# A change to a kernel

A Trainium2 kernel in Tile. Each change is traced through the code before it is run; then its result is given, and at the end why.

## The inputs

From the reference program:

~~~python
D_MODEL = 1024
BATCH = 1
SEQ = 256
DEPTH = 1
CHUNK = 64
N_META = 16
D_MIX = D_MODEL
A_WIDTH = D_MIX // 2
A_HEAD_DIM = 64
A_HEADS = A_WIDTH // (2 * A_HEAD_DIM)
B_WIDTH = D_MIX - A_WIDTH
B_KEY_DIM = 128
B_VAL_DIM = 128
B_HEADS = B_WIDTH // B_VAL_DIM
ROPE_THETA = 10000.0
Q_BLOCK = 128
A_QK = A_HEADS * 2 * A_HEAD_DIM
A_V = A_HEADS * 2 * A_HEAD_DIM
B_QF = B_HEADS * B_KEY_DIM
B_IG = B_HEADS * B_VAL_DIM
IN_SPLITS = (A_QK, A_QK, A_V, B_QF, B_QF, B_IG, B_IG)
D_IN = A_QK * 2 + A_V + B_QF * 2 + B_IG * 2
N_EXPERTS = 32
TOP_K = 4
D_EXPERT = D_MODEL
SWIGLU_ALPHA = 1.702
SWIGLU_LIMIT = 7.0
EXPERT_BLOCK = 256
DEEPNORM_ALPHA = (2 * DEPTH) ** 0.25
DEEPNORM_BETA = (8 * DEPTH) ** -0.25
LN_EPS = 1e-5
RMS_EPS = 1e-5
kernel_name = 'hybrid_diffattn_hgrn2_moe_block'
_drawn_inputs = setup_inputs
def setup_inputs(seed: int = 0) -> dict:
    key = jax.random.key(seed)
    ks = jax.random.split(key, 24)
    f32 = jnp.float32
    nrm = lambda k, s: jax.random.normal(k, s, f32)
    return {
        'x': nrm(ks[0], (BATCH, SEQ, D_MODEL)),
        'meta_tokens': nrm(ks[1], (N_META, D_MODEL)),
        'ln_emb_g': 1.0 + 0.02 * nrm(ks[2], (D_MODEL,)),
        'ln_emb_b': 0.02 * nrm(ks[3], (D_MODEL,)),
        'w_in': nrm(ks[4], (DEPTH, D_MODEL, D_IN)) * D_MODEL ** -0.5,
        'lambda_q1': 0.1 * nrm(ks[5], (DEPTH, A_HEAD_DIM)),
        'lambda_k1': 0.1 * nrm(ks[6], (DEPTH, A_HEAD_DIM)),
        'lambda_q2': 0.1 * nrm(ks[7], (DEPTH, A_HEAD_DIM)),
        'lambda_k2': 0.1 * nrm(ks[8], (DEPTH, A_HEAD_DIM)),
        'subln_g': 1.0 + 0.02 * nrm(ks[9], (DEPTH, 2 * A_HEAD_DIM)),
        'hgrn_lb_table': 0.5 * nrm(ks[10], (DEPTH + 1, B_QF)),
        'hgrn_norm_g': 1.0 + 0.02 * nrm(ks[11], (DEPTH, B_VAL_DIM)),
        'w_out': nrm(ks[12], (DEPTH, D_MIX, D_MODEL)) * (D_MIX ** -0.5) * DEEPNORM_BETA,
        'ln1_g': 1.0 + 0.02 * nrm(ks[13], (DEPTH, D_MODEL)),
        'ln1_b': 0.02 * nrm(ks[14], (DEPTH, D_MODEL)),
        'w_router': nrm(ks[15], (DEPTH, D_MODEL, N_EXPERTS)) * D_MODEL ** -0.5,
        'b_router': 0.01 * nrm(ks[16], (DEPTH, N_EXPERTS)),
        'w_gate_up': nrm(ks[17], (DEPTH, N_EXPERTS, D_MODEL, 2 * D_EXPERT)) * D_MODEL ** -0.5,
        'b_gate_up': 0.01 * nrm(ks[18], (DEPTH, N_EXPERTS, 2 * D_EXPERT)),
        'w_down': nrm(ks[19], (DEPTH, N_EXPERTS, D_EXPERT, D_MODEL)) * (D_EXPERT ** -0.5) * DEEPNORM_BETA,
        'b_down': 0.01 * nrm(ks[20], (DEPTH, N_EXPERTS, D_MODEL)),
        'ln2_g': 1.0 + 0.02 * nrm(ks[21], (DEPTH, D_MODEL)),
        'ln2_b': 0.02 * nrm(ks[22], (DEPTH, D_MODEL)),
    }
def setup_inputs(seed=0):
    import zlib
    import numpy as np
    out = dict(_drawn_inputs(seed))
    spreads = {}
    factors = {'lambda_q1': 8.0,
     'subln_g': 3.368,
     'hgrn_lb_table': 2.848,
     'hgrn_norm_g': 4.573,
     'b_router': 3.047,
     'b_gate_up': 8.0,
     'b_down': 8.0,
     'ln2_g': 2.745,
     'ln2_b': 2.828}
    for name, (base, spread) in spreads.items():
        noise = np.random.default_rng([zlib.crc32(name.encode()), seed]).standard_normal(out[name].shape)
        drawn = base * np.exp(spread * noise) if base else spread * noise
        out[name] = jnp.asarray(drawn.astype(out[name].dtype))
    for name, factor in factors.items():
        out[name] = (out[name] * factor).astype(out[name].dtype)
    return out
~~~

## The kernel

This version passes the check below. Parts that the changes do not touch are left out, as marked.

~~~python
import math
from contextlib import ExitStack
import numpy as np
import concourse.bacc as bacc
import concourse.bass as bass
import concourse.tile as tile
from concourse import mybir
from concourse.bass_utils import run_bass_kernel_spmd
F32 = mybir.dt.float32
F32R = mybir.dt.float32r
I32 = mybir.dt.int32
U32 = mybir.dt.uint32
AF = mybir.ActivationFunctionType
OP = mybir.AluOpType
PSUM = mybir.MemoryType.PSUM if hasattr(mybir, "MemoryType") else bass.MemoryType.PSUM
P = 128
D = 1024
T = 256
NM = 16
L = T + NM
NE = 32
SL = 64
KT = D // P
ALPHA = 2.0 ** 0.25
LAM0 = 0.8 - 0.6 * math.exp(0.0)
EPS = 1e-5
RING, RAW, SPL, T1, T4 = 6, 4, 3, 10, 4
PIECES = ([j for m in range(4) for j in (16 + m, 12 + m)] + [20, 21, 22, 23, 24, 25, 26, 27]
          + [j for m in range(4) for j in (m, 4 + m)] + [8, 9, 10, 11])
HEADS = [4, 5, 6, 7, 0, 1, 2, 3]
C_ID, C_TRI, C_ONE, C_IOTA, C_IOTA1 = 0, 128, 256, 384, 416
C_KC = C_IOTA1 + 256
C_KR, C_GRP, C_CAP = C_KC + 2, C_KC + 2 + NE, C_KC + 6 + NE
NC_CONST = C_CAP + NE
E_ROT, E_AVG, E_COS = 0, 128, 256
E_SIN, E_MSK = E_COS + L, E_COS + 2 * L
NC_MIX = E_MSK + 5 * 64
V_EG, V_EB, V_SUB, V_HN, V_LB, V_LAM, V_G1, V_B1 = 0, 8, 16, 17, 18, 26, 30, 38
NC_VEC, NC_VEC0 = 46, 16
STEPS = """
# ... lines 41 to 72 left out
NS = 2
UNITS = [(0, 1), (30, 31), (28, 29), (26, 27), (2,), (24, 25), (22, 23), (3,), (20, 21), (18, 19), (4,), (16, 17),
# ... lines 75 to 111 left out
def build(ctx, tc, x, meta, consts_d, mixc_d, vecs_d, rows_d, win_d, wout_d, wr_d, br_d, bgu_d, bdn_d, wexp_d, out):
    nc = tc.nc
    cpool = ctx.enter_context(tc.tile_pool(name="cpool", bufs=1))
    small = ctx.enter_context(tc.tile_pool(name="small", bufs=2))
    ps = ctx.enter_context(tc.tile_pool(name="ps", bufs=2, space=bass.MemoryType.PSUM))
# ... lines 117 to 119 left out
    wpool = wst.enter_context(tc.tile_pool(name="wpool", bufs=1, side="right"))
    rawst = ExitStack()
    pool = rawst.enter_context(tc.tile_pool(name="pro", bufs=1, side="right"))
    ring = ctx.enter_context(tc.tile_pool(name="ring", bufs=RING))
    def slot(name):
        return ring.tile([P, 4096], F32, name=name, tag="w")
    c4, c1, c2, c3 = (slot("c%d" % i) for i in range(4))
    def bank(tag):
        return ps.tile([P, 512], F32, name="ps_" + tag, tag=tag, bufs=4 if tag == "s" else 2)
    def t1(name, shape=(P, L), dt=F32):
        return cpool.tile(list(shape), dt, name=name, tag="t1", bufs=T1)
    def t4(name, shape=(P, D), dt=F32):
        return cpool.tile(list(shape), dt, name=name, tag="t4", bufs=T4)
    h = cpool.tile([P, 2, D], F32, name="h")
    con = cpool.tile([P, NC_CONST], F32, name="con")
    vec = cpool.tile([P, NC_VEC], F32, name="vec")
    mixc = pool.tile([P, NC_MIX], F32, name="mixc")
# ... lines 137 to 139 left out
    def fetch(i):
        t = pool.tile([P, 1024], F32, name="wraw", tag="raw", bufs=RAW)
        nc.sync.dma_start(t, win_d[i] if i < 28 else wout_d[i - 28])
        wraw[i] = t
    parts = {}
    def split(i):
        raw = wraw.pop(i)
        hi = wpool.tile([P, 1024], F32R, name="whi", tag="hi", bufs=SPL)
        lo = wpool.tile([P, 1024], F32R, name="wlo", tag="lo", bufs=SPL)
        nc.scalar.copy(hi, raw)
        eng = nc.gpsimd if i < 3 or i % 2 else nc.vector
        eng.tensor_tensor(lo, raw, hi.bitcast(F32), op=OP.subtract)
        parts[i] = (hi, lo)
        if i + RAW < 36:
            fetch(i + RAW)
    epst = cpool.tile([P, 1], F32, name="epst")
    nc.vector.memset(epst, EPS)
    warm = small.tile([P, 1], F32, name="warm", bufs=1)
# ... lines 158 to 168 left out
    wr = cpool.tile([P, KT, NE], F32, name="wr")
    br = cpool.tile([1, NE], F32, name="br")
    brb = cpool.tile([P, NE], F32, name="brb")
    bgu = cpool.tile([P, 512], F32, name="bgu")
# ... lines 173 to 176 left out
    def row_bcast(r, name):
        t = t4(name)
        nc.sync.dma_start(t, bass.AP(tensor=rows_d.tensor, offset=rows_d.offset + r * D, ap=[[0, P], [1, D]]))
        return t
    def ln_stats(src, n, nm):
        st = small.tile([P, 2, 6], F32, name="st_" + nm, tag="st", bufs=3)
        for c in range(2):
            nc.vector.bn_stats(st[:n, c, :], src[:, c * 512:(c + 1) * 512])
        mv = small.tile([P, 2], F32, name="mv_" + nm, tag="mv", bufs=3)
        nc.vector.bn_aggr(mv[:n], st[:n])
        sd = small.tile([P, 1], F32, name="sd_" + nm, tag="sd", bufs=3)
        nc.scalar.activation(sd[:n], mv[:n, 1:2], AF.Sqrt, bias=epst[:n], scale=1.0)
        rs = small.tile([P, 1], F32, name="rs_" + nm, tag="rs", bufs=3)
        nc.vector.reciprocal(rs[:n], sd[:n])
        return mv[:n, 0:1], rs[:n]
    hH = c1[:, 0:KT * L].bitcast(F32R).rearrange("p (k t) -> p k t", k=KT)
    hL7 = pool.tile([P, L], F32R, name="hL7")
    hL = [c1[:, (KT + k) * L:(KT + k + 1) * L].bitcast(F32R) for k in range(KT - 1)] + [hL7]
    for i in range(2):
        split(i)
    tb = [bank(t) for t in ("pj", "pj", "g", "g", "s", "s", "s", "s")]
    for src, n, c0 in ((hm[:, :], NM, 0), (h[:, 0, :], P, NM), (h[:, 1, :], P, NM + P)):
        mu, rs = ln_stats(src, n, "e")
# ... lines 200 to 208 left out
    lb = cpool.tile([P, 4], F32, name="lb")
    olb = cpool.tile([P, 4], F32, name="olb")
    nlam = cpool.tile([P, 1], F32, name="nlam")
    sub8 = cpool.tile([P, 1], F32, name="sub8")
    def bounds():
        nc.sync.dma_start(vec[:, NC_VEC0:], vecs_d[:, NC_VEC0:])
        lbd = small.tile([P, 4], F32, name="lbd", bufs=1)
        nc.vector.tensor_tensor(lbd, vec[:, V_LB:V_LB + 4], vec[:, V_LB + 4:V_LB + 8], op=OP.subtract)
        nc.scalar.activation(lb, lbd, AF.Sigmoid)
        nc.vector.tensor_scalar(olb, lb, -1.0, 1.0, op0=OP.mult, op1=OP.add)
        nc.vector.tensor_scalar(sub8, vec[:, V_SUB:V_SUB + 1], 1.0 - LAM0, None, op0=OP.mult)
    def lam():
        lp = small.tile([64, 2], F32, name="lp", bufs=1)
        nc.vector.tensor_tensor(lp, vec[0:64, V_LAM:V_LAM + 2], vec[0:64, V_LAM + 2:V_LAM + 4], op=OP.mult)
        b = bank("g")
        nc.tensor.matmul(b[:, 0:2], ones[0:64, :], lp, start=True, stop=True)
        le = small.tile([P, 2], F32, name="le", bufs=1)
        nc.scalar.activation(le, b[:, 0:2], AF.Exp)
        nc.vector.scalar_tensor_tensor(nlam, le[:, 1:2], -LAM0, le[:, 0:1], op0=OP.add, op1=OP.subtract)
# ... lines 228 to 244 left out
    def residual():
        eg, eb = row_bcast(0, "eg"), row_bcast(1, "eb")
        rows["g1"], rows["b1"] = row_bcast(2, "g1"), row_bcast(3, "b1")
        for a in range(2):
            nc.gpsimd.tensor_tensor(h[:, a, :], h[:, a, :], eg, op=OP.mult)
            nc.gpsimd.tensor_tensor(h[:, a, :], h[:, a, :], eb, op=OP.add)
    rc, rings = [0], []
    def chunk(src, parts=1):
# ... lines 253 to 255 left out
        if i == RING + 1:
            t = cpool.tile([P, 4096], F32, name="wchunk", tag="yacc")
        elif j < RING:
            t = ring.tile([P, 4096], F32, name="wchunk", tag="w")
        else:
            t = rings[0 if j == RING else 1].tile([P, 4096], F32, name="wchunk", tag="w")
# ... lines 262 to 265 left out
    def project(i, n, post):
        whi, wlo = parts.pop(i)
        b = bank("pj")
        for k in range(KT):
            ks = slice(k * P, (k + 1) * P)
            for j, (w, v) in enumerate(((whi, hH[:, k]), (whi, hL[k]), (wlo, hH[:, k]))):
                nc.tensor.matmul(b[:, 0:n], w[:, ks], v[:, L - n:L], start=(k == 0 and j == 0),
                                 stop=(k == KT - 1 and j == 2))
        post(b[:, 0:n])
    def part(c, o, n, rows=P):
        return c[0:rows, o:o + n]
# ... lines 277 to 279 left out
    Tns = [part(c3, 3584, 512), pool.tile([P, 256], F32, name="Tn1")]
    Tmns = [pool.tile([P, 32], F32, name="Tmn%d" % i) for i in range(2)]
    Tm = pool.tile([P, 4, NM], F32, name="Tm")
    Km = pool.tile([P, 4, NM], F32, name="Km")
# ... lines 284 to 286 left out
    vmt = pool.tile([NM, 512], F32, name="vm")
# ... lines 288 to 297 left out
    def take(bufs, key):
        turn[key] = turn.get(key, -1) + 1
        return bufs[turn[key] % len(bufs)]
    yHL = cpool.tile([P, 2, 8, T], F32R, name="yHL", tag="yacc")
    yH, yL = yHL[:, 0], yHL[:, 1]
    def post_f(m):
        def post(b):
            s, s2 = t1("sgf"), t1("sgn")
            nc.scalar.activation(s, b, AF.Sigmoid)
            nc.scalar.activation(s2, b, AF.Sigmoid, scale=-1.0)
            lo, hi = olb[:, m:m + 1], lb[:, m:m + 1]
            nc.vector.tensor_scalar(Tm[:, m, :], s[:, 0:NM], lo, hi, op0=OP.mult, op1=OP.add)
            nc.vector.tensor_scalar(Tx[:, m, :], s[:, NM:L], lo, hi, op0=OP.mult, op1=OP.add)
            nc.vector.tensor_scalar(Km[:, m, :], s2[:, 0:NM], lo, None, op0=OP.mult)
            nc.vector.tensor_scalar(Kx[:, m, :], s2[:, NM:L], lo, None, op0=OP.mult)
        return post
    def post_q(m):
        def post(b):
            s = t1("sgq")
            nc.scalar.activation(s[:, 0:T], b, AF.Sigmoid)
            nc.vector.scalar_tensor_tensor(Qx[:, m, :], b, float(P) ** -0.5, s[:, 0:T], op0=OP.mult, op1=OP.mult)
        return post
    def post_g(m):
        def post(b):
            s = t1("sgg")
            nc.scalar.activation(s[:, 0:T], b, AF.Sigmoid)
            nc.vector.tensor_tensor(sg[:, m, :], b, s[:, 0:T], op=OP.mult)
        return post
    st = {}
    def hg_diag():
        for c in range(2):
            b = bank("s")
            for j in range(4):
                i = c * 4 + j
                nc.tensor.matmul(b[:, j * P:(j + 1) * P], Kx[:, i // 2, (i % 2) * P:(i % 2 + 1) * P],
                                 Qx[:, i // 2, (i % 2) * P:(i % 2 + 1) * P], start=True, stop=True)
            nc.vector.tensor_tensor(ATd.rearrange("p h a t -> p (h a) t")[:, c * 4:(c + 1) * 4, :],
                                    b.rearrange("p (i t) -> p i t", t=P),
                                    ident[:, None, :].to_broadcast([P, 4, P]), op=OP.mult)
        nc.vector.tensor_tensor(Qf, Qf, Tf, op=OP.mult)
        st["T"], st["Tm"] = Tf, Tm.rearrange("p h t -> p (h t)")
# ... lines 339 to 382 left out
    def hg_meta():
        for c in range(2):
            b = bank("s")
            for j in range(2):
                nc.tensor.matmul(b[0:NM, j * T:(j + 1) * T], Km[:, 2 * c + j, :], Qx[:, 2 * c + j, :],
                                 start=True, stop=True)
            nc.scalar.copy(ATm[:, 2 * c:2 * c + 2, :].rearrange("p h t -> p (h t)"), b[0:NM])
    def post_v(nm, m):
        def post(b):
            s = take(vts, "vt")
            nc.scalar.copy(s, b)
            vals[nm, m] = s
        return post
    def v_turn(nm, m):
        vx, vm = vals[nm]
        s = vals.pop((nm, m))
        c = bank("g")
        nc.tensor.transpose(c[0:NM, 0:P], s[:, 0:NM], ident)
        for a in range(2):
            nc.tensor.transpose(c[:, P + a * P:2 * P + a * P], s[:, NM + a * P:NM + (a + 1) * P], ident)
        nc.vector.tensor_copy(vm[:, m * P:(m + 1) * P], c[0:NM, 0:P])
        nc.vector.tensor_copy(vx[:, :, m * P:(m + 1) * P], c[:, P:3 * P].rearrange("p (a t) -> p a t", a=2))
    rp = {}
    def post_r(key, n):
        def post(b):
            s = take(rss, "rs")
            nc.scalar.copy(s[:, 0:n], b)
            rp[key] = s
        return post
    def rope(key, dst, m, n):
        s = rp.pop(key)
        c = bank("g")
        nc.tensor.matmul(c[:, 0:n], mixc[:, E_ROT:E_ROT + P], s[:, 0:n], start=True, stop=True)
        t = t1("rt")
        nc.vector.tensor_tensor(t[:, 0:n], c[:, 0:n], mixc[:, E_SIN + L - n:E_SIN + L], op=OP.mult)
        nc.gpsimd.tensor_tensor(s[:, 0:n], s[:, 0:n], mixc[:, E_COS + L - n:E_COS + L], op=OP.mult)
        nc.vector.tensor_tensor(dst[:, m, :], s[:, 0:n], t[:, 0:n], op=OP.add)
    os = {}
    def square(row, o):
        sq = t1("sq")
        nc.scalar.activation(sq[:, 0:T], o, AF.Square)
        os[row] = (o, sq)
    def fin(row):
# ... lines 426 to 438 left out
        nc.vector.tensor_tensor(yL[:, row, :], y, yH[:, row, :].bitcast(F32), op=OP.subtract)
    aT = {}
    def scores(hh, a):
        nk = NM + P * (a + 1)
# ... lines 443 to 446 left out
        mx = small.tile([P, 2], F32, name="mx", bufs=3)
# ... lines 448 to 452 left out
        z = small.tile([P, 2], F32, name="z", bufs=3)
# ... lines 454 to 459 left out
        nc.vector.scalar_tensor_tensor(p[:, 0, 0:nk], p[:, 0, 0:nk], z[:, 0:1], p[:, 1, 0:nk],
                                       op0=OP.mult, op1=OP.add)
        aT[hh, a] = p
    def a_turn(hh, a):
        p = aT.pop((hh, a))
        if a == 0:
            aT[hh] = (take(aTms, "aTm"), take(aT0s, "aT0"))
        aTm, aT0 = aT[hh]
        c = bank("g")
        nc.tensor.transpose(c[0:NM, 0:P], p[:, 0, 0:NM], ident)
        for s in range(a + 1):
            nc.tensor.transpose(c[:, (s + 1) * P:(s + 2) * P], p[:, 0, NM + s * P:NM + (s + 1) * P], ident)
        nc.scalar.copy(aTm[:, a * P:(a + 1) * P], c[0:NM, 0:P])
        nc.scalar.copy(aT0[:, a * P:(2 * a + 1) * P], c[:, P:(a + 2) * P])
    def out_a(hh):
        aTm, aT0 = aT.pop(hh)
        va, vam = vals["a"]
        o = bank("s")[:, 0:T]
        hs = slice(hh * P, (hh + 1) * P)
        nc.tensor.matmul(o, vam[:, hs], aTm, start=True, stop=False)
        nc.tensor.matmul(o, va[:, 0, hs], aT0[:, 0:T], start=False, stop=False)
        nc.tensor.matmul(o[:, P:T], va[:, 1, hs], aT0[:, T:T + P], start=False, stop=True)
        square(hh, o)
    def out_b(hh):
        vb, vbm = vals["b"]
        o = bank("s")[:, 0:T]
        hs = slice(hh * P, (hh + 1) * P)
        nc.tensor.matmul(o, vbm[:, hs], ATm[:, hh, :], start=True, stop=False)
        nc.tensor.matmul(o[:, 0:P], vb[:, 0, hs], ATd[:, hh, 0, :], start=False, stop=False)
        nc.tensor.matmul(o[:, P:T], vb[:, 0, hs], ATx[:, hh, :], start=False, stop=False)
        nc.tensor.matmul(o[:, P:T], vb[:, 1, hs], ATd[:, hh, 1, :], start=False, stop=True)
        square(4 + hh, o)
    posts = []
    for m in range(4):
        posts += [(L, post_f(m)), (T, post_q(m))]
    posts += [(L, post_v("b", m)) for m in range(4)]
    posts += [(T, post_g(m)) for m in range(4)]
    for m in range(4):
        posts += [(T, post_r(("q", m), T)), (L, post_r(("k", m), L))]
    posts += [(L, post_v("a", m)) for m in range(4)]
    pre, mix = [], []
    def prefetch(n):
        for _ in range(n):
            pre.append(chunk(wexp_d[len(pre)]))
    def begin(a):
        mix.append([bank("s" if a else "pj") for _ in range(2)])
    def mixin(a, n):
        k = HEADS[n]
        whi, wlo = parts[28 + n]
        for c in range(2):
            cs = slice(c * 512, (c + 1) * 512)
            for j in range(3):
                y = (yL if j == 1 else yH)[:, k]
                nc.tensor.matmul(mix[a][c], y[:, a * P:(a + 1) * P], (wlo if j == 2 else whi)[:, cs],
                                 start=(n == 0 and j == 0), stop=(n == KT - 1 and j == 2))
    def close():
        rawst.close()
        rings.append(ctx.enter_context(tc.tile_pool(name="ring2", bufs=1)))
    do = dict(project=lambda i: project(i, *posts[i]), split=split, prefetch=prefetch, fold=router_fold, residual=residual,
              diagonal=hg_diag, lam=lam, level=hg_level, meta=hg_meta, out_a=out_a, out_b=out_b, norm=fin, scores=scores,
              turn=a_turn, values_a=lambda m: v_turn("a", m), values_b=lambda m: v_turn("b", m), begin=begin, mix=mixin,
              rope_q=lambda m: rope(("q", m), qT, m, T), rope_k=lambda m: rope(("k", m), kT, m, L), close=close)
    bounds()
    split(2)
    for step in STEPS.strip().replace("\n", ",").split(","):
        name, *args = step.split()
        do[name](*map(int, args))
    wst.close()
    rings.append(ctx.enter_context(tc.tile_pool(name="ring3", bufs=2, side="right")))
    prefetch(3)
    msk = cpool.tile([P, 2, NE], F32, name="msk")
    gat = cpool.tile([P, 2, NE], F32, name="gat")
    psm = cpool.tile([P, 2, NE], F32, name="psm")
    hTs, mus = {}, {}
    def total1(a):
        ha = h[:, a, :]
        for c in range(2):
            cs = slice(c * 512, (c + 1) * 512)
            nc.vector.scalar_tensor_tensor(ha[:, cs], ha[:, cs], ALPHA, mix[a][c], op0=OP.mult, op1=OP.add)
        mus[a] = ln_stats(ha, P, "l1")
    def turn1(a):
        hTs[a] = t4("h1T", (P, KT, P))
        for c in range(2):
            b = bank("s")
            for k in range(4):
                nc.tensor.transpose(b[:, k * P:(k + 1) * P], h[:, a, (c * 4 + k) * P:(c * 4 + k + 1) * P], ident)
            nc.scalar.copy(hTs[a][:, c * 4:c * 4 + 4, :], b.rearrange("p (k t) -> p k t", t=P))
    lg = bank("g").rearrange("p (a q e) -> p a q e", a=2, q=8)
    def logits(a):
        for k in range(KT):
            nc.tensor.matmul(lg[:, a, 0:4, :], hTs[a][:, k, :], wr[:, k, None, :].to_broadcast([P, 4, NE]),
                             start=(k == 0), stop=(k == KT - 1))
    ls = small.tile([P, 2, NE], F32, name="lgs", bufs=1)
    m8 = small.tile([P, 2, 8], F32, name="m8", bufs=1)
    def choose(a):
        nc.vector.scalar_tensor_tensor(ls[:, a, :], lg[:, a, 0, :], mus[a][1], brb, op0=OP.mult, op1=OP.add)
        i8 = small.tile([P, 8], U32, name="i8")
        nc.vector.max(m8[:, a, :], ls[:, a, :])
        nc.vector.max_index(i8, m8[:, a, :], ls[:, a, :])
        f8 = small.tile([P, 8], F32, name="f8")
        nc.vector.tensor_copy(f8, i8)
        eq = small.tile([P, 4, NE], F32, name="eq", bufs=1)
        nc.vector.tensor_tensor(eq, con[:, None, C_IOTA:C_IOTA + NE].to_broadcast([P, 4, NE]),
                                f8[:, 0:4][:, :, None].to_broadcast([P, 4, NE]), op=OP.is_equal)
        nc.vector.tensor_reduce(msk[:, a, :], eq.rearrange("p j e -> p e j"), axis=mybir.AxisListType.X, op=OP.add)
    cn = bank("g")[:, 0:2 * NE].rearrange("p (a e) -> p a e", a=2)
    def position(a):
        nc.tensor.matmul(cn[:, a, :], con[:, C_TRI:C_TRI + P], msk[:, a, :], start=True, stop=(a == 0))
        if a:
            nc.tensor.matmul(cn[:, a, :], ones, msk[:, 0, :], start=False, stop=True)
        nc.vector.scalar_tensor_tensor(psm[:, a, :], cn[:, a, :], 1.0, msk[:, a, :], op0=OP.add, op1=OP.mult)
    g1, b1 = rows["g1"], rows["b1"]
    def affine(a):
        mu, rs = mus[a]
        ha = h[:, a, :]
        nmr = small.tile([P, 1], F32, name="nmr")
        nc.vector.scalar_tensor_tensor(nmr, mu, -1.0, rs, op0=OP.mult, op1=OP.mult)
        c0 = 512 if a else 0
        if a:
            nc.vector.scalar_tensor_tensor(ha[:, 0:c0], ha[:, 0:c0], mu, g1[:, 0:c0], op0=OP.subtract, op1=OP.mult)
            nc.vector.scalar_tensor_tensor(ha[:, 0:c0], ha[:, 0:c0], rs, b1[:, 0:c0], op0=OP.mult, op1=OP.add)
        nc.scalar.activation(ha[:, c0:], ha[:, c0:], AF.Identity, bias=nmr, scale=rs)
        nc.gpsimd.tensor_tensor(ha[:, c0:], ha[:, c0:], g1[:, c0:], op=OP.mult)
        nc.gpsimd.tensor_tensor(ha[:, c0:], ha[:, c0:], b1[:, c0:], op=OP.add)
    def weigh(a):
        nm = small.tile([P, 1], F32, name="nm")
        nc.vector.tensor_scalar(nm, m8[:, a, 0:1], -1.0, None, op0=OP.mult)
        ex = small.tile([P, NE], F32, name="ex")
        nc.scalar.activation(ex, ls[:, a, :], AF.Exp, bias=nm, scale=1.0)
        e4 = small.tile([P, 4], F32, name="e4")
        zz = small.tile([P, 1], F32, name="zz")
        nc.scalar.activation(e4, m8[:, a, 0:4], AF.Exp, bias=nm, scale=1.0, accum_out=zz)
        nc.vector.reciprocal(zz, zz)
        nc.vector.scalar_tensor_tensor(gat[:, a, :], ex, zz, msk[:, a, :], op0=OP.mult, op1=OP.mult)
    def hot(pc, n, base=0):
        w = P // n
        G = t1("G", (P, 2, n, w))
        nc.vector.tensor_tensor(G, con[:, None, None, C_IOTA1 + base:C_IOTA1 + base + w].to_broadcast([P, 2, n, w]),
                                pc[:, :, :, None].to_broadcast([P, 2, n, w]), op=OP.is_equal)
        return G
    def hot1(G, pc, n, a):
        w = P // n
        nc.vector.tensor_tensor(G[:, a], con[:, None, C_IOTA1:C_IOTA1 + w].to_broadcast([P, n, w]),
                                pc[:, a, :][:, :, None].to_broadcast([P, n, w]), op=OP.is_equal)
    def gather(G, amid=None):
        XT = t4("XT", (P, KT, P))
        bs = [bank("s") for _ in range(2)]
        for a in range(2):
            if a and amid:
                amid()
            for k in range(KT):
                nc.tensor.matmul(bs[k // 4][:, k % 4 * P:(k % 4 + 1) * P], h[:, a, k * P:(k + 1) * P],
                                 G[:, a].rearrange("p n w -> p (n w)"), start=(a == 0 and k % 4 == 0),
                                 stop=(a == 1 and k % 4 == 3))
        for c in range(2):
            (nc.vector.tensor_copy if c else nc.scalar.copy)(XT[:, c * 4:(c + 1) * 4, :],
                                                             bs[c].rearrange("p (k s) -> p k s", s=P))
        return XT
    def gated(G, gc, n):
        Gg = t1("Gg", (P, 2, n, P // n))
        nc.vector.tensor_tensor(Gg, G, gc[:, :, :, None].to_broadcast([P, 2, n, P // n]), op=OP.mult)
        return Gg
    def turned(Gg):
        cb = bank("g")
        for a in range(2):
            nc.tensor.transpose(cb[:, a * P:(a + 1) * P], Gg[:, a].rearrange("p n w -> p (n w)"), ident)
        C = t1("C", (P, 2, P))
        nc.vector.tensor_copy(C, cb[:, 0:T].rearrange("p (a t) -> p a t", a=2))
        return C
    def swiglu(gu):
        g = t1("g", (P, 256))
        up = t1("up", (P, 256))
        sgm = t1("sgm", (P, 256))
        nc.vector.tensor_scalar(g, gu[:, 0:256], 7.0, None, op0=OP.min)
        nc.scalar.activation(sgm, g, AF.Sigmoid, scale=1.702)
        nc.vector.tensor_scalar(up, gu[:, 256:512], 7.0, -7.0, op0=OP.min, op1=OP.max)
        nc.vector.scalar_tensor_tensor(up, up, 1.0, g, op0=OP.add, op1=OP.mult)
        nc.vector.tensor_tensor(up, up, sgm, op=OP.mult)
        return up
    def act_turn(up):
        tr = bank("g")
        for c in range(2):
            nc.tensor.transpose(tr[:, c * P:(c + 1) * P], up[:, c * P:(c + 1) * P], ident)
        at = t1("at", (P, 2, P))
        nc.vector.tensor_copy(at, tr[:, 0:256].rearrange("p (c s) -> p c s", c=2))
        return at
    def expert64(X, Y, u, w, sel, amid=()):
        def then(p):
            for q, f in amid:
                if p == q:
                    f()
        def gate_up(pp, half=None):
            gu = bank("pj")
            for ab in range(2):
                nc.tensor.matmul(gu[ab * 64:(ab + 1) * 64, :], sel(pp * 2 + ab).to_broadcast([P, SL]), bgu,
                                 start=True, stop=False)
            for kh in range(2):
                wv = w(pp * 2 + kh).rearrange("p (k c) -> p k c", k=4)
                for k in range(4):
                    for ab in range(2):
                        nc.tensor.matmul(gu[ab * 64:(ab + 1) * 64, :], X[:, kh * 4 + k, u * SL:(u + 1) * SL],
                                         wv[:, k, ab * 512:(ab + 1) * 512], start=False, stop=(kh == 1 and k == 3))
                if half and kh == 0:
                    half()
                then(pp * 2 + kh)
            return swiglu(gu)
        def down(c):
            wv = w(4 + c).rearrange("p (f c) -> p f c", f=KT)
            for f in range(KT):
                if f == 4 and c == 0:
                    aTs.append(act_turn(ups[1]))
                for ab in range(2):
                    nc.tensor.matmul(dn[ab * 64:(ab + 1) * 64, c * 256:(c + 1) * 256],
                                     aTs[f // 4][:, f % 2, f // 2 % 2 * 64:f // 2 % 2 * 64 + 64],
                                     wv[:, f, ab * 256:(ab + 1) * 256], start=(f == 0), stop=(f == KT - 1))
            for ab in range(2):
                (nc.vector.tensor_copy if ab else nc.scalar.copy)(
                    Y[u * 64:(u + 1) * 64, c * 512 + ab * 256:c * 512 + (ab + 1) * 256],
                    dn[ab * 64:(ab + 1) * 64, c * 256:(c + 1) * 256])
        ups = [gate_up(0)]
        aTs = []
        ups.append(gate_up(1, lambda: aTs.append(act_turn(ups[0]))))
        then(4)
        dn = bank("g")
        down(0)
        then(5)
        down(1)
    def expert128(X, Y, w, sel, amid=()):
        def then(p):
            for q, f in amid:
                if p == q:
                    f()
        def gate_up(pp):
            gus = [bank("s" if pp else "pj") for _ in range(2)]
            for ab in range(2):
                nc.tensor.matmul(gus[ab], sel(pp * 2 + ab).to_broadcast([P, P]), bgu, start=True, stop=False)
            for kh in range(2):
                wv = w(pp * 2 + kh).rearrange("p (k c) -> p k c", k=4)
                for ab in range(2):
                    for k in range(4):
                        nc.tensor.matmul(gus[ab], X[:, kh * 4 + k, :], wv[:, k, ab * 512:(ab + 1) * 512],
                                         start=False, stop=(kh == 1 and k == 3))
                then(pp * 2 + kh)
            return [swiglu(g) for g in gus]
        def down(c):
            wv = w(4 + c).rearrange("p (f c) -> p f c", f=KT)
            for f in range(KT):
                if f == 4 and c == 0:
                    aT.extend(act_turn(v) for v in ups[2:4])
                nc.tensor.matmul(dn[c], aT[f // 2][:, f % 2, :], wv[:, f, :], start=(f == 0), stop=(f == KT - 1))
            (nc.vector.tensor_copy if c else nc.scalar.copy)(Y[:, c * 512:(c + 1) * 512], dn[c])
        ups = gate_up(0)
        ups += gate_up(1)
        aT = [act_turn(v) for v in ups[0:2]]
        then(4)
        dn = [bank("pj") for _ in range(2)]
        down(0)
        then(5)
        down(1)
    def spread(q):
        row = late["both"][:, 2 + q, :]
        for c in range(2):
            b = bank("s")
            nc.tensor.matmul(b, ones[0:1, :], row[0:1, c * 512:(c + 1) * 512], start=True, stop=True)
            nc.scalar.copy(row[:, c * 512:(c + 1) * 512], b)
    def combine(C, Y):
        acc = late["both"]
        for a in range(2):
            for c in range(2):
                cs = slice(c * 512, (c + 1) * 512)
                o = bank("s")
                nc.tensor.matmul(o, C[:, a, :], Y[:, cs], start=True, stop=True)
                nc.vector.tensor_tensor(acc[:, a, cs], acc[:, a, cs], o, op=OP.add)
    def dynamic(e6, parts=1):
        return lambda i: chunk(wexp_d[bass.ds(e6 + i, 1)].rearrange("a p c -> p (a c)"), parts if i > 2 else 1)
    def weights(r, parts=1):
        if r < NS:
            return lambda i: pre[r * 6 + i] if r * 6 + i < len(pre) else chunk(wexp_d[r * 6 + i])
        return dynamic(nc.sync.value_load(ordi[0:1, r:r + 1], min_val=0, max_val=(NE - 1) * 6), parts)
    perm = small.tile([P, NE], F32, name="perm", bufs=1)
    cc = small.tile([P, 1], F32, name="cc", bufs=1)
    ordi = cpool.tile([1, 65], I32, name="ordi")
    sels = cpool.tile([P, 4, NE], F32, name="sels")
    psms = cpool.tile([P, 2, NE], F32, name="psms")
    gats = cpool.tile([P, 2, NE], F32, name="gats")
    gatx = cpool.tile([P, 2, NE], F32, name="gatx")
    def ranks():
        b = bank("g")
        for a in range(2):
            for q in range(4):
                nc.tensor.matmul(b[q * NE:(q + 1) * NE, 0:1], msk[:, a, :], ones[:, 0:1], start=(a == 0), stop=(a == 1))
        for a in range(2):
            nc.tensor.matmul(b[:, NE:2 * NE], ones, msk[:, a, :], start=(a == 0), stop=(a == 1))
        nc.vector.tensor_copy(cc, b[:, 0:1])
        kc = small.tile([P, 1], F32, name="kc", bufs=1)
        nc.vector.scalar_tensor_tensor(kc, cc, float(NE), con[:, C_KC:C_KC + 1], op0=OP.mult, op1=OP.add)
        kr = small.tile([P, NE], F32, name="kr", bufs=1)
        nc.vector.scalar_tensor_tensor(kr, b[:, NE:2 * NE], float(NE), con[:, C_KR:C_KR + NE], op0=OP.mult, op1=OP.add)
        rk = small.tile([P, 1], F32, name="rk", bufs=1)
        nc.vector.tensor_scalar(kr, kr, kc, 0.0, op0=OP.is_gt, op1=OP.add, accum_out=rk)
        nc.vector.tensor_scalar(perm, con[:, C_IOTA:C_IOTA + NE], rk, None, op0=OP.is_equal)
    def places():
        b = bank("g")
        nc.tensor.matmul(b[0:1, 0:NE], con[0:NE, C_KC + 1:C_KC + 2], perm[0:NE, :], start=True, stop=True)
        nc.tensor.matmul(b[0:1, NE:2 * NE], cc[0:NE, :], perm[0:NE, :], start=True, stop=True)
        ordf = small.tile([1, 65], F32, name="ordf", bufs=1)
        nc.vector.tensor_copy(ordf[:, 0:NE], b[0:1, 0:NE])
        nc.vector.tensor_tensor(ordf[:, NE:2 * NE], b[0:1, NE:2 * NE], con[0:1, C_CAP:C_CAP + NE], op=OP.is_gt)
        nc.vector.tensor_reduce(ordf[:, 64:65], ordf[:, NE:2 * NE], axis=mybir.AxisListType.X, op=OP.max)
        nc.vector.tensor_copy(ordi, ordf)
    late = {}
    def gates_turn():
        late["bdn"] = t4("bdn", (NE, D))
        nc.scalar.dma_start(late["bdn"], bdn_d)
        late["gT"] = gT = t1("gT", (NE, T))
        for a in range(2):
            gt = bank("g")
            nc.tensor.transpose(gt[0:NE, 0:P], gat[:, a, :], ident)
            nc.scalar.copy(gT[:, a * P:(a + 1) * P], gt[0:NE, 0:P])
    def places_turn():
        late["pT"] = pT = t1("pT", (NE, 2, P))
        for a in range(2):
            b = bank("g")
            nc.tensor.transpose(b[0:NE, 0:P], psm[:, a, :], ident)
            nc.scalar.copy(pT[:, a, :], b[0:NE, 0:P])
    def sort():
        pT, gT = late.pop("pT"), late["gT"]
        for q in range(4):
            nc.vector.tensor_scalar(sels[:, q, :], perm, con[:, C_GRP + q:C_GRP + q + 1], None, op0=OP.mult)
        for a in range(2):
            b = bank("g")
            nc.tensor.matmul(b[:, 0:NE], pT[:, a, :], perm[0:NE, :], start=True, stop=True)
            nc.tensor.matmul(b[:, NE:2 * NE], gT[:, a * P:(a + 1) * P], perm[0:NE, :], start=True, stop=True)
            nc.vector.tensor_copy(psms[:, a, :], b[:, 0:NE])
            nc.vector.tensor_copy(gats[:, a, :], b[:, NE:2 * NE])
        nc.vector.tensor_tensor(gatx, psms, con[:, None, C_CAP:C_CAP + NE].to_broadcast([P, 2, NE]), op=OP.is_gt)
        nc.vector.tensor_tensor(gatx, gatx, gats, op=OP.mult)
    def begin_acc():
        late["both"] = cpool.tile([P, 4, D], F32, name="acc", tag="yacc")
        for q in range(2):
            nc.scalar.dma_start(late["both"][0:1, 2 + q, :], rows_d[4 + q:5 + q, :])
        acc, bdn, gT = late["both"], late.pop("bdn"), late.pop("gT")
        for a in range(2):
            for c in range(2):
                cs = slice(c * 512, (c + 1) * 512)
                b = bank("s")
                nc.tensor.matmul(b, gT[:, a * P:(a + 1) * P], bdn[:, cs], start=True, stop=True)
                nc.vector.scalar_tensor_tensor(acc[:, a, cs], h[:, a, cs], ALPHA, b, op0=OP.mult, op1=OP.add)
    total1(0)
    turn1(0)
    mixin(1, KT - 1)
    logits(0)
    total1(1)
    turn1(1)
    choose(0)
    affine(0)
    logits(1)
    position(0)
    choose(1)
    affine(1)
    G = t1("G", (P, 2, 2, SL))
    hot1(G, psm[:, :, 0:2], 2, 0)
    XT = gather(G, lambda: (position(1), hot1(G, psm[:, :, 0:2], 2, 1)))
    ranks()
    total, Cs, Ys, Gs = {}, {}, {}, {}
    coming = {0: XT}
    def one_hots(i):
        us = slice(UNITS[i][0], UNITS[i][0] + len(UNITS[i]))
        Gs[i] = hot(psms[:, :, us], len(UNITS[i]))
        coming[i] = gather(Gs[i])
    def slot_gates(i):
        us = slice(UNITS[i][0], UNITS[i][0] + len(UNITS[i]))
        Cs[i] = turned(gated(Gs[i], gats[:, :, us], len(UNITS[i])))
    def weigh_first():
        for a in range(2):
            weigh(a)
        Gs[0] = gated(G, gat[:, :, 0:2], 2)
    def turn_first():
        gates_turn()
        Cs[0] = turned(Gs[0])
    def begin_total():
        for a in range(2):
            total[a] = [bank("s") for _ in range(2)]
            for c in range(2):
                nc.tensor.matmul(total[a][c], ident, late["both"][:, a, c * 512:(c + 1) * 512], start=True, stop=False)
    end = len(UNITS) - 1
    for i, unit in enumerate(UNITS):
        XT = coming.pop(i)
        Ys[i] = t4("Y")
        for u, r in enumerate(unit):
            amid = []
            if u == 0 and i:
                amid.append((4, lambda: combine(Cs.pop(i - 1), Ys.pop(i - 1))))
            if u and i == end:
                amid.append((4, begin_total))
            if i in (end - 2, end - 1) and u == len(unit) - 1:
                amid.append((3, lambda: spread(i - end + 2)))
            if i == 0:
                amid += ([(0, places), (0, weigh_first), (1, turn_first), (2, places_turn), (3, sort)] if u == 0 else
                         [(2, begin_acc)])
            if u == len(unit) - 1 and i < end:
                amid += [(4, lambda: one_hots(i + 1)), (5, lambda: slot_gates(i + 1))]
            if i == 0:
                sel = lambda q: ident[:, q * NE + r:q * NE + r + 1]
            else:
                sel = lambda q: sels[:, q, r:r + 1]
            if len(unit) == 2:
                expert64(XT, Ys[i], u, weights(r, 4 if i == end and u else 1), sel, amid)
            else:
                expert128(XT, Ys[i], weights(r), sel, amid)
    for a in range(2):
        for c in range(2):
            nc.tensor.matmul(total[a][c], Cs[end][:, a, :], Ys[end][:, c * 512:(c + 1) * 512], start=False, stop=True)
    ov = out.rearrange("(a p) d -> p a d", p=P)
    acc = late["both"]
    def finish(src):
        g2, b2 = acc[:, 2, :], acc[:, 3, :]
        for a in range(2):
            res = t4("res")
            st = small.tile([P, 2, 6], F32, name="st_l2", tag="st", bufs=3)
            for c in range(2):
                nc.vector.bn_stats(st[:, c, :], src(a, c))
            mv = small.tile([P, 2], F32, name="mv_l2", tag="mv", bufs=3)
            nc.vector.bn_aggr(mv, st)
            rs = small.tile([P, 1], F32, name="rs_l2", tag="rs", bufs=3)
            nc.scalar.activation(rs, mv[:, 1:2], AF.Sqrt, bias=epst, scale=1.0)
            nc.vector.reciprocal(rs, rs)
            nmr = small.tile([P, 1], F32, name="nmr_l2", tag="nmr")
            nc.vector.scalar_tensor_tensor(nmr, mv[:, 0:1], -1.0, rs, op0=OP.mult, op1=OP.mult)
            f0, f1 = res[:, 0:512], res[:, 512:1024]
            nc.scalar.activation(f0, src(a, 0), AF.Identity, bias=nmr, scale=rs)
            (nc.vector if a else nc.gpsimd).tensor_tensor(f0, f0, g2[:, 0:512], op=OP.mult)
            nc.vector.scalar_tensor_tensor(f1, src(a, 1), mv[:, 0:1], g2[:, 512:1024], op0=OP.subtract, op1=OP.mult)
            nc.vector.scalar_tensor_tensor(f1, f1, rs, b2[:, 512:1024], op0=OP.mult, op1=OP.add)
            (nc.vector if a else nc.gpsimd).tensor_tensor(f0, f0, b2[:, 0:512], op=OP.add)
            for c, f in ((0, f0), (1, f1)):
                (nc.scalar if c else nc.sync).dma_start(ov[:, a, c * 512:(c + 1) * 512], f)
    finish(lambda a, c: total[a][c])
    for a in range(2):
        for c in range(2):
            nc.scalar.copy(acc[:, a, c * 512:(c + 1) * 512], total[a][c])
    order.close()
    anyv = nc.values_load(ordi[0:1, 64:65], min_val=0, max_val=1)
    with tc.If(anyv > 0):
        with tc.For_i(0, NE, 1) as r:
            ovr = nc.values_load(ordi[0:1, bass.ds(r + NE, 1)], min_val=0, max_val=1)
            with tc.If(ovr > 0):
                pc = small.tile([P, 2, 1], F32, name="pc", bufs=1)
                gc = small.tile([P, 2, 1], F32, name="gc", bufs=1)
                sc = small.tile([P, 4, 1], F32, name="sc", bufs=1)
                nc.vector.tensor_copy(pc, psms[:, :, bass.ds(r, 1)])
                nc.vector.tensor_copy(gc, gatx[:, :, bass.ds(r, 1)])
                nc.vector.tensor_copy(sc, sels[:, :, bass.ds(r, 1)])
                e6 = nc.sync.value_load(ordi[0:1, bass.ds(r, 1)], min_val=0, max_val=(NE - 1) * 6)
                for base in (0, P):
                    G = hot(pc, 1, base)
                    XT = gather(G)
                    C = turned(gated(G, gc, 1))
                    Y = t4("Y")
# ... lines 919 to 948 left out
def kernel(**inputs):
    nc = bacc.Bacc("TRN2", target_bir_lowering=False, num_devices=1)
    arrays, args = {}, []
    for name, a in layouts(inputs).items():
        a = np.ascontiguousarray(a)
        arrays["in_" + name] = a
        args.append(nc.dram_tensor("in_" + name, a.shape, mybir.dt.from_np(a.dtype), kind="ExternalInput").ap())
    out = nc.dram_tensor("out_0", (T, D), F32, kind="ExternalOutput").ap()
    with tile.TileContext(nc) as tc, ExitStack() as ctx:
        build(ctx, tc, *args, out)
    r = run_bass_kernel_spmd(nc, [arrays], core_ids=[0])
    return r.results[0]["out_0"].reshape(1, T, D)
~~~

## The check

Each version is built for the chip and then run in the instruction-level simulator with its race detector on. The run must end, and the outputs must be finite and agree with the reference within bounds. A version can fail by a data race, a semaphore race, a deadlock, NaN or inf, wrong values, a read of memory that it has not written, or a refusal by the build. The simulator fills memory that was never written with NaN and refuses most reads of bytes that still belong to an earlier tile. Tile gives a tile its slot at its first write; tiles of one tag take their slots in the order in which the code first writes them, while other ready work may be reordered; a deadlock over slots is found when the kernel is built. The race detector takes semaphore waits and drains, with what follows from them, as order. Queue order serves between TensorE's matmuls and transposes, except in the row-tile case below; on another engine it does not order a compute instruction's write after an earlier compute instruction's read, whatever the distance. It also counts as data races, when nothing orders them, two engines on one PSUM bank and 32-partition quadrant, reads included; two matmuls from different row tiles of one tiling mode into one bank and quadrant; and two Pool instructions in which different Q7 cores both read or both write the same 16 partitions, the cores being counted from each operand's start partition. A wait on an engine's compute instruction covers its earlier compute instructions. Most reads of SBUF or PSUM bytes last written under another tensor's name are refused, padding included.

## Change 1, to the kernel above

~~~diff
--- before.py
+++ after.py
@@ -666,21 +666,20 @@
         def down(c):
             wv = w(4 + c).rearrange("p (f c) -> p f c", f=KT)
             for f in range(KT):
-                if f == 4 and c == 0:
-                    aTs.append(act_turn(ups[1]))
                 for ab in range(2):
-                    nc.tensor.matmul(dn[ab * 64:(ab + 1) * 64, c * 256:(c + 1) * 256],
+                    nc.tensor.matmul(dn[c][ab * 64:(ab + 1) * 64, 0:256],
                                      aTs[f // 4][:, f % 2, f // 2 % 2 * 64:f // 2 % 2 * 64 + 64],
                                      wv[:, f, ab * 256:(ab + 1) * 256], start=(f == 0), stop=(f == KT - 1))
             for ab in range(2):
                 (nc.vector.tensor_copy if ab else nc.scalar.copy)(
                     Y[u * 64:(u + 1) * 64, c * 512 + ab * 256:c * 512 + (ab + 1) * 256],
-                    dn[ab * 64:(ab + 1) * 64, c * 256:(c + 1) * 256])
+                    dn[c][ab * 64:(ab + 1) * 64, 0:256])
         ups = [gate_up(0)]
         aTs = []
         ups.append(gate_up(1, lambda: aTs.append(act_turn(ups[0]))))
         then(4)
-        dn = bank("g")
+        aTs.append(act_turn(ups[1]))
+        dn = [bank("s") for _ in range(2)]
         down(0)
         then(5)
         down(1)
@@ -704,14 +703,13 @@
         def down(c):
             wv = w(4 + c).rearrange("p (f c) -> p f c", f=KT)
             for f in range(KT):
-                if f == 4 and c == 0:
-                    aT.extend(act_turn(v) for v in ups[2:4])
                 nc.tensor.matmul(dn[c], aT[f // 2][:, f % 2, :], wv[:, f, :], start=(f == 0), stop=(f == KT - 1))
             (nc.vector.tensor_copy if c else nc.scalar.copy)(Y[:, c * 512:(c + 1) * 512], dn[c])
         ups = gate_up(0)
         ups += gate_up(1)
         aT = [act_turn(v) for v in ups[0:2]]
         then(4)
+        aT += [act_turn(v) for v in ups[2:4]]
         dn = [bank("pj") for _ in range(2)]
         down(0)
         then(5)
~~~

### Trace

1. The hunks in order.
 - `down` in `expert64`: drops the mid-loop `act_turn(ups[1])`. The output moves from `dn[ab*64.., c*256..]` in one "g" bank to `dn[c][ab*64.., 0:256]`.
 - Copies to `Y`: the source moves in the same way.
 - Before `down(0)`: `act_turn(ups[1])` comes after `then(4)`, and `dn` becomes two tiles of tag "s".
 - `expert128`: `act_turn` of `ups[2:4]` moves ahead of `dn`, whose tag stays "pj".

2. Indices in `down`. For f=0, `aTs[0][:, 0, 0:64]`; for f=3, `aTs[0][:, 1, 64:128]`; for f=4, `aTs[1][:, 0, 0:64]`; for f=7, `aTs[1][:, 1, 64:128]`. `aTs` now holds two entries before f=0: one from the `half` callback, one from the new line. All are written before their reads.

3. Accumulation flags. Is any group cleared by another? In `dn[c]`, ab=0 writes partitions 0-63 and ab=1 writes 64-127, columns 0:256 in both. Each has one `start=True` at f=0. By the Trainium skill on PSUM, the clear covers the bank on the written quadrants only, so the two halves leave each other alone. The copies read exactly columns 0:256, after f=7. Values hold.

4. Tag "t1" (10 slots). Does the moved `act_turn` alter first-write order? Before, `at` for `ups[1]` was written inside `down(0)`, after `then(4)` and before `then(5)`. It still is. The same holds for `ups[2:4]` in `expert128`: `then(4)` may write a `G`, then the `at` tiles follow, then `then(5)`. The order is unchanged.

5. Tag "g" (2 slots). `expert64` no longer takes a long-lived "g" bank. In `expert128`, the two `tr` tiles are each read at once by `tensor_copy`, so they release without waiting on `dn`. Nothing stays held.

6. Tag "s" (4 slots), first unit. The `bank("s")` pair for `mix[1]` is last read in `total1(1)`, before any expert. At u=0, `dn` takes two slots and its copies to `Y` free them. At u=1, `begin_acc` takes four in turn, each read by its own vector instruction. Then `one_hots(1)` takes two, copied to `XT`, and `dn` takes two. All of these drain.

7. Tag "s", a middle unit of two. At u=0, `combine` takes four in turn, each released by its `acc` add. At u=1, `gather` takes two, then `dn` takes two. Each `dn` release needs only its `down` matmuls and two copies. No cycle here.

8. Tag "s", the last unit. Its tuple is in the unprinted part of `UNITS`, but its length follows from printed code: `if u and i == end: amid.append((4, begin_total))` is the only filler of `total`, and the final loop indexes `total[a][c]`. So that unit has at least two members, and `len(unit) == 2` selects `expert64`. At u=1, `then(4)` runs `begin_total`, in which `total[a] = [bank("s") for _ in range(2)]` for a=0,1 gives four tiles. All four are first written by `nc.tensor.matmul(total[a][c], ident, ..., start=True, stop=False)`. That is the whole tag.

9. Next comes `dn = [bank("s") for _ in range(2)]`, tiles five and six after those four were taken. Can `dn[0]` find a slot? It must await the release of a `total` tile. Their later accessors are `matmul(total[a][c], Cs[end][:, a, :], Ys[end][...], start=False, stop=True)`, the reads in `finish` and the copies to `acc`. That matmul reads `Ys[end]`, whose rows 64-127 are written at u=1 only by the copies from `dn[c]`.

10. Could `dn` be written ahead of `total`? Tiles of one tag are first written in code order, and `begin_total` comes before `dn`, so no. Could an early matmul release help? A release depends on all accessors, including those after `Ys[end]`. The circle is: `dn[0]` slot → release of `total[0][0]` → closing matmul → `Ys[end]` → copy from `dn[0]` → `dn[0]` slot. The old code took `dn` from "g", apart from these four.

11. Remaining places. The overflow loop's expert call is left out; if it uses `expert128`, its `dn` is "pj". The operands stay legal: matmul into PSUM, vector and scalar copies out of it to SBUF. The new `dn` tiles have different banks for c=0 and c=1, so no new bank sharing arises.

12. Weighing. Steps 2 to 7 leave values and ordering intact. Steps 8 to 10 give a cycle over PSUM slots that does not depend on data or schedule, and slot cycles are found when the kernel is built, ahead of any simulation. The forecast is a deadlock over tag "s" at the second expert of the last unit.

Verdict before the run: it deadlocks (chance of passing: 3 in 100).

### Result

The version deadlocked.

~~~text
DeadlockException: Deadlock detected!
Tile ps_s_6792 (needed by I-6799, InstMatmult from kernel.py::670) is waiting for a slot of tag 's' of pool 'ps' (bufs=4); all of that tag's slots are held by ps_s_6779, ps_s_6780, ps_s_6783, ps_s_6784.
If the tiles on a line above must be live at the same time, raise bufs= for their tag or give some of them another tag.
  line 955, in kernel: with tile.TileContext(nc) as tc, ExitStack() as ctx:
~~~

## Trying a fix

Steps 8 to 10 found this fault. The holders ps_s_6779, ps_s_6780, ps_s_6783 and ps_s_6784 are the four `total` tiles; ps_s_6792, needed by I-6799 at line 670, is `dn[0]`, with `bufs=4`. `dn` needs a tag free of `total`: "pj", as in `expert128`.

~~~diff
--- before.py
+++ after.py
@@ -680,5 +680,5 @@
         then(4)
         aTs.append(act_turn(ups[1]))
-        dn = [bank("s") for _ in range(2)]
+        dn = [bank("pj") for _ in range(2)]
         down(0)
         then(5)
~~~

By `down(0)` the two `gu` tiles need only their `swiglu` reads to free both "pj" slots, and `mix[0]` was last read in `total1(0)`. The `dn` tiles then await only their matmuls and copies to `Y`, so no circle closes through `total`. The next expert's `gate_up` waits for those copies, which wait for nothing later. A count of eight banks is unchanged. The remaining risk is a second slot cycle over "t1" from the hoisted `act_turn`, whose first-write order is the same; it weighs little. Chance of passing: 94 in 100.

The patched version passed the check.

The run confirms that taking `dn` from "pj" removes the slot cycle; the patched version was not run on a chip. The patch cures the fault. It keeps the split `dn` and both `act_turn` moves, and takes back only the choice of tag "s". What it gives up is some freedom: the next `expert64` or `expert128` waits in its first `gate_up` for "pj" slots that the `dn` copies free.

## Why change 1 failed

The rule that decides the case is from the section on the check: a tile gets its slot at its first write, in code order within a tag, and a deadlock over slots is found when the kernel is built. Before the change, `dn = bank("g")` kept `dn` off tag "s", so the four `total` tiles could stay open while `down` produced the rows of `Ys[end]` that close them.

On a chip. The build stops while the instructions are being ordered, so no program exists and nothing reaches a chip.

The trace in hindsight. The forecast was right, and steps 8 to 10 decided it.

Step 8 worked around the unprinted end of `UNITS`. It showed at least two members, while `expert64` needs exactly two; the message settles that, since its line 670 is the `down` matmul of `expert64`. Step 11 left the overflow loop open behind its unprinted lines, and the failure does not depend on it. The patched version keeps the `act_turn` moves and the split `dn`, and its pass agrees with steps 2 to 5.

To carry over. When an accumulator is moved to another PSUM tag, count the tiles of that tag still live at its first write in every unit, callbacks such as `begin_total` included, and check whether those that wait for a result of the moved accumulator still leave it a slot.
